# Rescheduling the attention-output prefetch, its high/low split and the stage-0 variance matmul in the trunk's output projection

A Trainium2 kernel in raw Bass, reviewed for correctness before it was run.

## The reference

~~~python
import math
import jax, jax.numpy as jnp
from jax import lax
import numpy as np
D_MODEL = 1024
BATCH = 1
SEQ = 1024
DEPTH = 2
DEC_BATCH = 8
DEC_SEQ = 1
PAST_LEN = 4096
PAGE_SIZE = 128
HEAD_DIM = 64
ROT_DIM = HEAD_DIM // 4
ROPE_THETA = 500000.0
DILATED_GROUPS = ((128, 1), (512, 4), (2048, 16))
N_GROUPS_A = len(DILATED_GROUPS)
N_HEADS_A = D_MODEL // HEAD_DIM
N_HEADS_B = D_MODEL // HEAD_DIM
N_KV_HEADS_B = 2
GQA_B = N_HEADS_B // N_KV_HEADS_B
WINDOW_B = 128
BLOCK_B = 128
D_FF = 2816
CONV_W = 3
N_MIXERS = 2
N_LAYERS_A = (DEPTH + 1) // 2
N_LAYERS_B = DEPTH // 2
ALPHA = (2.0 * DEPTH) ** 0.25
BETA = (8.0 * DEPTH) ** -0.25
LN_EPS = 1e-5
NEG_INF = -1e30
SCALE = 1.0 / math.sqrt(HEAD_DIM)
kernel_name = "hybrid_dilated_swa_sink_convffn_step"
def rope(x, pos):
    half = ROT_DIM // 2
    inv_freq = ROPE_THETA ** (-jnp.arange(half, dtype=jnp.float32) * 2.0 / ROT_DIM)
    ang = pos.astype(jnp.float32)[:, None] * inv_freq[None, :]
    ang = ang.reshape((ang.shape[0],) + (1,) * (x.ndim - 3) + (half,))
    cos, sin = jnp.cos(ang), jnp.sin(ang)
    x1, x2, rest = x[..., :half], x[..., half:ROT_DIM], x[..., ROT_DIM:]
    return jnp.concatenate([(x1 * cos - x2 * sin).astype(x.dtype),
                            (x2 * cos + x1 * sin).astype(x.dtype), rest], axis=-1)
def layer_norm(x, g, b):
    xf = x.astype(jnp.float32)
    mu = xf.mean(-1, keepdims=True)
    var = jnp.square(xf - mu).mean(-1, keepdims=True)
    return ((xf - mu) * lax.rsqrt(var + LN_EPS) * g + b).astype(x.dtype)
def band_pair(xb):
    prev = jnp.concatenate([jnp.zeros_like(xb[:, :1]), xb[:, :-1]], axis=1)
    return jnp.concatenate([prev, xb], axis=2)
def masked_softmax_lse(s, mask):
    s = jnp.where(mask, s, NEG_INF)
    m = s.max(axis=-1, keepdims=True)
    e = jnp.exp(s - m)
    den = e.sum(axis=-1, keepdims=True)
    return e / den, (m + jnp.log(den))[..., 0]
def sink_softmax(s, mask, sinks):
    sink = sinks.astype(jnp.float32).reshape((1, N_KV_HEADS_B, GQA_B) + (1,) * (s.ndim - 3))
    s = jnp.where(mask, s, NEG_INF)
    m = jnp.maximum(s.max(axis=-1, keepdims=True), sink)
    e = jnp.exp(s - m)
    return e / (e.sum(axis=-1, keepdims=True) + jnp.exp(sink - m))
def merge_by_denominator(outs, lses):
    o = jnp.stack(outs)
    w = jax.nn.softmax(jnp.stack(lses), axis=0)
    return jnp.sum(w[..., None] * o, axis=0)
def a_project(x, pos, w_qkv):
    B, T, _ = x.shape
    qkv = (x @ w_qkv).reshape(B, T, N_GROUPS_A, 3, N_HEADS_A, HEAD_DIM)
    return rope(qkv[:, :, :, 0], pos), rope(qkv[:, :, :, 1], pos), qkv[:, :, :, 2]
def dilated_band_attention(q, k, v, win, dil):
    B, S, H, Dh = q.shape
    band = win // dil
    L = S // dil
    nb = -(-L // band)
    Lp = nb * band
    def to_classes(t):
        t = t.reshape(B, L, dil, H, Dh).transpose(0, 2, 1, 3, 4).reshape(B * dil, L, H, Dh)
        return jnp.pad(t, ((0, 0), (0, Lp - L), (0, 0), (0, 0))).reshape(B * dil, nb, band, H, Dh)
    qb = to_classes(q)
    kk = band_pair(to_classes(k))
    vv = band_pair(to_classes(v))
    s = jnp.einsum('nbqhd,nbphd->nhbqp', qb, kk).astype(jnp.float32) * SCALE
    i = jnp.arange(band)[:, None]
    p = jnp.arange(2 * band)[None, :]
    dist = band + i - p
    blk = jnp.arange(nb)[:, None, None]
    mask = (dist >= 0) & (dist <= band) & ((blk > 0) | (p >= band))
    probs, lse = masked_softmax_lse(s, mask)
    o = jnp.einsum('nhbqp,nbphd->nbqhd', probs, vv)
    o = o.reshape(B, dil, Lp, H, Dh)[:, :, :L].transpose(0, 2, 1, 3, 4).reshape(B, S, H, Dh)
    lse = lse.transpose(0, 2, 3, 1).reshape(B, dil, Lp, H)[:, :, :L].transpose(0, 2, 1, 3).reshape(B, S, H)
    return o, lse
def mixer_a_prompt(x, pos, w_qkv, w_o):
    B, S, _ = x.shape
    q, k, v = a_project(x, pos, w_qkv)
    outs, lses, states = [], [], []
    for g, (win, dil) in enumerate(DILATED_GROUPS):
        o, lse = dilated_band_attention(q[:, :, g], k[:, :, g], v[:, :, g], win, dil)
        outs.append(o)
        lses.append(lse)
        keep = min(win, S)
        states.append(jnp.stack([k[:, S - keep:, g], v[:, S - keep:, g]], axis=1))
    y = merge_by_denominator(outs, lses).astype(x.dtype).reshape(B, S, N_HEADS_A * HEAD_DIM) @ w_o
    return y, states
def mixer_a_sample(x, pos, bufs, w_qkv, w_o):
    B, T, _ = x.shape
    q, k, v = a_project(x, pos, w_qkv)
    outs, lses, states = [], [], []
    for g, (win, dil) in enumerate(DILATED_GROUPS):
        buf = bufs[g]
        L = buf.shape[2]
        new_st = jnp.concatenate([buf[:, :, T:], jnp.stack([k[:, :, g], v[:, :, g]], axis=1)], axis=2)
        idx = L + jnp.arange(T)[:, None] - dil * jnp.arange(win // dil + 1)[None, :]
        valid = idx >= 0
        in_head = (idx < T)[None, None, :, :, None, None]
        g_head = buf[:, :, jnp.clip(idx, 0, T - 1)]
        g_tail = new_st[:, :, jnp.clip(idx - T, 0, L - 1)]
        kvg = jnp.where(in_head, g_head, g_tail)
        s = jnp.einsum('bthd,btkhd->bhtk', q[:, :, g], kvg[:, 0]).astype(jnp.float32) * SCALE
        probs, lse = masked_softmax_lse(s, valid[None, None])
        outs.append(jnp.einsum('bhtk,btkhd->bthd', probs, kvg[:, 1]))
        lses.append(lse.transpose(0, 2, 1))
        states.append(new_st)
    y = merge_by_denominator(outs, lses).astype(x.dtype).reshape(B, T, N_HEADS_A * HEAD_DIM) @ w_o
    return y, states
def b_project(x, pos, w_qkv, b_qkv):
    B, T, _ = x.shape
    qkv = x @ w_qkv + b_qkv
    nq = N_HEADS_B * HEAD_DIM
    nkv = N_KV_HEADS_B * HEAD_DIM
    q = rope(qkv[..., :nq].reshape(B, T, N_KV_HEADS_B, GQA_B, HEAD_DIM), pos)
    k = rope(qkv[..., nq:nq + nkv].reshape(B, T, N_KV_HEADS_B, HEAD_DIM), pos)
    v = qkv[..., nq + nkv:].reshape(B, T, N_KV_HEADS_B, HEAD_DIM)
    return q, k, v
def mixer_b_prompt(x, pos, w_qkv, b_qkv, sinks, w_o, b_o):
    B, S, _ = x.shape
    q, k, v = b_project(x, pos, w_qkv, b_qkv)
    nb = S // BLOCK_B
    qb = q.reshape(B, nb, BLOCK_B, N_KV_HEADS_B, GQA_B, HEAD_DIM)
    kk = band_pair(k.reshape(B, nb, BLOCK_B, N_KV_HEADS_B, HEAD_DIM))
    vv = band_pair(v.reshape(B, nb, BLOCK_B, N_KV_HEADS_B, HEAD_DIM))
    s = jnp.einsum('bnqhgd,bnphd->bhgnqp', qb, kk).astype(jnp.float32) * SCALE
    i = jnp.arange(BLOCK_B)[:, None]
    p = jnp.arange(2 * BLOCK_B)[None, :]
    dist = BLOCK_B + i - p
    blk = jnp.arange(nb)[:, None, None]
    mask = (dist >= 0) & (dist < WINDOW_B) & ((blk > 0) | (p >= BLOCK_B))
    probs = sink_softmax(s, mask, sinks)
    o = jnp.einsum('bhgnqp,bnphd->bnqhgd', probs, vv).astype(x.dtype).reshape(B, S, N_HEADS_B * HEAD_DIM)
    keep = min(WINDOW_B, S)
    return o @ w_o + b_o, jnp.stack([k[:, S - keep:], v[:, S - keep:]], axis=1)
def mixer_b_sample(x, pos, buf, w_qkv, b_qkv, sinks, w_o, b_o):
    B, T, _ = x.shape
    q, k, v = b_project(x, pos, w_qkv, b_qkv)
    L = buf.shape[2]
    kf = jnp.concatenate([buf[:, 0], k], axis=1)
    vf = jnp.concatenate([buf[:, 1], v], axis=1)
    s = jnp.einsum('bthgd,brhd->bhgtr', q, kf).astype(jnp.float32) * SCALE
    dist = L + jnp.arange(T)[:, None] - jnp.arange(L + T)[None, :]
    mask = (dist >= 0) & (dist < WINDOW_B)
    probs = sink_softmax(s, mask, sinks)
    o = jnp.einsum('bhgtr,brhd->bthgd', probs, vf).astype(x.dtype).reshape(B, T, N_HEADS_B * HEAD_DIM)
    return o @ w_o + b_o, jnp.stack([kf[:, T:], vf[:, T:]], axis=1)
def conv_ffn(x, prev, w_up, conv_w, conv_b, w_down):
    T = x.shape[1]
    gu = x @ w_up
    g, u = gu[..., :D_FF], gu[..., D_FF:]
    gfull = jnp.concatenate([prev.astype(g.dtype), g], axis=1)
    gc = conv_b + sum(conv_w[j] * gfull[:, j:j + T] for j in range(CONV_W))
    return (jax.nn.silu(gc) * u) @ w_down, gfull[:, T:]
def setup_inputs(seed: int = 0) -> dict:
    key = jax.random.key(seed)
    ks = jax.random.split(key, 24)
    f32 = jnp.float32
    def nrm(k, shape, scale):
        return jax.random.normal(k, shape, f32) * scale
    x_prompt = nrm(ks[0], (BATCH, SEQ, D_MODEL), 1.0)
    x_sample = nrm(ks[1], (DEC_BATCH, DEC_SEQ, D_MODEL), 1.0)
    cache_a1 = nrm(ks[2], (N_LAYERS_A, DEC_BATCH, 2, min(DILATED_GROUPS[0][0], PAST_LEN), N_HEADS_A, HEAD_DIM), 1.0)
    cache_a2 = nrm(ks[3], (N_LAYERS_A, DEC_BATCH, 2, min(DILATED_GROUPS[1][0], PAST_LEN), N_HEADS_A, HEAD_DIM), 1.0)
    cache_a3 = nrm(ks[4], (N_LAYERS_A, DEC_BATCH, 2, min(DILATED_GROUPS[2][0], PAST_LEN), N_HEADS_A, HEAD_DIM), 1.0)
    cache_b = nrm(ks[5], (N_LAYERS_B, DEC_BATCH, 2, min(WINDOW_B, PAST_LEN), N_KV_HEADS_B, HEAD_DIM), 1.0)
    state_ffn = nrm(ks[6], (DEPTH, DEC_BATCH, CONV_W - 1, D_FF), 1.0)
    wa = nrm(ks[7], (N_LAYERS_A, D_MODEL, N_GROUPS_A, 3, N_HEADS_A * HEAD_DIM), D_MODEL ** -0.5)
    w_qkv_a = (wa * jnp.array([1.0, 1.0, BETA], f32)[:, None]).reshape(N_LAYERS_A, D_MODEL, -1)
    w_o_a = nrm(ks[8], (N_LAYERS_A, N_HEADS_A * HEAD_DIM, D_MODEL), (N_HEADS_A * HEAD_DIM) ** -0.5 * BETA)
    col_scale_b = jnp.concatenate([jnp.ones(((N_HEADS_B + N_KV_HEADS_B) * HEAD_DIM,), f32),
                                   jnp.full((N_KV_HEADS_B * HEAD_DIM,), BETA, f32)])
    w_qkv_b = nrm(ks[9], (N_LAYERS_B, D_MODEL, (N_HEADS_B + 2 * N_KV_HEADS_B) * HEAD_DIM), D_MODEL ** -0.5) * col_scale_b
    b_qkv_b = nrm(ks[10], (N_LAYERS_B, (N_HEADS_B + 2 * N_KV_HEADS_B) * HEAD_DIM), 0.02)
    sinks_b = nrm(ks[11], (N_LAYERS_B, N_HEADS_B), 0.5)
    w_o_b = nrm(ks[12], (N_LAYERS_B, N_HEADS_B * HEAD_DIM, D_MODEL), (N_HEADS_B * HEAD_DIM) ** -0.5 * BETA)
    b_o_b = nrm(ks[13], (N_LAYERS_B, D_MODEL), 0.02)
    w_up = nrm(ks[14], (DEPTH, D_MODEL, 2 * D_FF), D_MODEL ** -0.5)
    conv_w = nrm(ks[15], (DEPTH, CONV_W, D_FF), 0.5)
    conv_b = nrm(ks[16], (DEPTH, D_FF), 0.02)
    w_down = nrm(ks[17], (DEPTH, D_FF, D_MODEL), D_FF ** -0.5 * BETA)
    ln_g = 1.0 + nrm(ks[18], (DEPTH, 2, D_MODEL), 0.02)
    ln_b = nrm(ks[19], (DEPTH, 2, D_MODEL), 0.02)
    return {"x_prompt": x_prompt, "x_sample": x_sample,
            "cache_a1": cache_a1, "cache_a2": cache_a2, "cache_a3": cache_a3,
            "cache_b": cache_b, "state_ffn": state_ffn,
            "w_qkv_a": w_qkv_a, "w_o_a": w_o_a,
            "w_qkv_b": w_qkv_b, "b_qkv_b": b_qkv_b, "sinks_b": sinks_b, "w_o_b": w_o_b, "b_o_b": b_o_b,
            "w_up": w_up, "conv_w": conv_w, "conv_b": conv_b, "w_down": w_down,
            "ln_g": ln_g, "ln_b": ln_b}
def reference(x_prompt, x_sample, cache_a1, cache_a2, cache_a3, cache_b, state_ffn,
              w_qkv_a, w_o_a, w_qkv_b, b_qkv_b, sinks_b, w_o_b, b_o_b,
              w_up, conv_w, conv_b, w_down, ln_g, ln_b):
    caches_a = (cache_a1, cache_a2, cache_a3)
    pos_p = jnp.arange(x_prompt.shape[1], dtype=jnp.int32)
    pos_s = PAST_LEN + jnp.arange(x_sample.shape[1], dtype=jnp.int32)
    xp, xs = x_prompt, x_sample
    new_a_p = [[] for _ in range(N_GROUPS_A)]
    new_a_s = [[] for _ in range(N_GROUPS_A)]
    new_b_p, new_b_s, new_f_p, new_f_s = [], [], [], []
    for i in range(DEPTH):
        j = i // N_MIXERS
        if i % N_MIXERS == 0:
            hp, st_p = mixer_a_prompt(xp, pos_p, w_qkv_a[j], w_o_a[j])
            hs, st_s = mixer_a_sample(xs, pos_s, [c[j] for c in caches_a], w_qkv_a[j], w_o_a[j])
            for g in range(N_GROUPS_A):
                new_a_p[g].append(st_p[g])
                new_a_s[g].append(st_s[g])
        else:
            hp, st_p = mixer_b_prompt(xp, pos_p, w_qkv_b[j], b_qkv_b[j], sinks_b[j], w_o_b[j], b_o_b[j])
            hs, st_s = mixer_b_sample(xs, pos_s, cache_b[j], w_qkv_b[j], b_qkv_b[j], sinks_b[j], w_o_b[j], b_o_b[j])
            new_b_p.append(st_p)
            new_b_s.append(st_s)
        xp = layer_norm(ALPHA * xp + hp, ln_g[i, 0], ln_b[i, 0])
        xs = layer_norm(ALPHA * xs + hs, ln_g[i, 0], ln_b[i, 0])
        zeros_prev = jnp.zeros((xp.shape[0], CONV_W - 1, D_FF), xp.dtype)
        fp, sp = conv_ffn(xp, zeros_prev, w_up[i], conv_w[i], conv_b[i], w_down[i])
        fs, ss = conv_ffn(xs, state_ffn[i], w_up[i], conv_w[i], conv_b[i], w_down[i])
        new_f_p.append(sp)
        new_f_s.append(ss)
        xp = layer_norm(ALPHA * xp + fp, ln_g[i, 1], ln_b[i, 1])
        xs = layer_norm(ALPHA * xs + fs, ln_g[i, 1], ln_b[i, 1])
    return (xp, xs,
            jnp.stack(new_a_p[0]), jnp.stack(new_a_s[0]),
            jnp.stack(new_a_p[1]), jnp.stack(new_a_s[1]),
            jnp.stack(new_a_p[2]), jnp.stack(new_a_s[2]),
            jnp.stack(new_b_p), jnp.stack(new_b_s),
            jnp.stack(new_f_p), jnp.stack(new_f_s))
_drawn_inputs = setup_inputs
def setup_inputs(seed=0):
    import zlib
    import numpy as np
    out = dict(_drawn_inputs(seed))
    spreads = {}
    factors = {'sinks_b': 25.268, 'b_o_b': 3.823, 'conv_b': 8.0}
    for name, (base, spread) in spreads.items():
        noise = np.random.default_rng([zlib.crc32(name.encode()), seed]).standard_normal(out[name].shape)
        drawn = base * np.exp(spread * noise) if base else spread * noise
        out[name] = __import__('jax').numpy.asarray(drawn.astype(out[name].dtype))
    for name, factor in factors.items():
        out[name] = (out[name] * factor).astype(out[name].dtype)
    return out
~~~

## The kernel before

This version passed the check below.

Parts that the change does not touch are left out, as marked.

~~~python
import math
from contextlib import ExitStack
import numpy as np
import concourse.bass as bass
from concourse import mybir
F32 = mybir.dt.float32
F32R = mybir.dt.float32r
ALU = mybir.AluOpType
ACT = mybir.ActivationFunctionType
AX_X = mybir.AxisListType.X
P = 128
D = 1024
SEQ = 1024
NS = 8
T = SEQ + NS
PAST = 4096
HD = 64
NH = D // HD
ROT = HD // 4
THETA = 500000.0
GROUPS = ((128, 1), (512, 4), (2048, 16))
NG = len(GROUPS)
DIL = [d for _, d in GROUPS]
NKV_B = 2
GQA_B = NH // NKV_B
DFF = 2816
ALPHA = (2.0 * 2) ** 0.25
LN_EPS = 1e-5
SCALE = 1.0 / math.sqrt(HD)
BIG = 1e30
KT = D // P
PAIRS = NH // 2
QT = SEQ // P
FT = DFF // P
CHUNKS = ((0, 352), (352, 352), (704, T - 704))
NCH = len(CHUNKS)
CW = 352
KEYS = 128
# ... lines 39 to 48 left out
def semaphore(nc, name, sems):
    sems.append(nc.alloc_semaphore(name))
# ... lines 51 to 83 left out
SUPER = QT // 2
CHUNKS_AT = ((0, 1, 2), (3, 4), (5, 6), (7, 8))
SPLIT_AT = {0: 1, 1: 2, 3: 3}
TURNED_AT = ((0,), (1, 2), (3, 4), (5,))
# ... lines 88 to 95 left out
def mixer_a(nc, x_hi, x_lo, dram, s_roll):
    ctx = ExitStack()
    sems = []
    with ctx:
        def sb(name, shape, dt=F32):
            return ctx.enter_context(nc.sbuf_tensor("a_" + name, shape, dt))
        def ps(name):
            return ctx.enter_context(nc.psum_tensor("a_" + name, [P, 512], F32))
        def sem(name):
            return semaphore(nc, "a_" + name, sems)
# ... lines 106 to 131 left out
        with ExitStack() as lent:
            def sb_lent(name, shape, dt=F32R):
                return lent.enter_context(nc.sbuf_tensor("a_" + name, shape, dt))
# ... lines 135 to 160 left out
        RD = len(ring)
# ... lines 162 to 194 left out
        NI = PAIRS * NG
        NB = NI * 3
        NU = NI * SUPER
# ... lines 198 to 855 left out
                pe.wait_ge(s_dn, 1)
                for half in range(2):
                    for g in range(NG):
                        dst = gb[1][:, g * PAIRS * NS:(g + 1) * PAIRS * NS].rearrange("p (m s) -> p m s", s=NS)
                        last = pe.matmul(dst[:, :, 4 * half:4 * half + 4], sel_h, dn[:, half, g], start=True, stop=True)
                last.then_inc(s_dfin, 1)
            def gather_heads(half):
                pe.wait_ge(s_dom, half + 1)
                dst = pv_bank[:, 0:PAIRS * NS].rearrange("p (m s) -> p m s", s=NS)
                for m in range(PAIRS):
                    last = pe.matmul(dst[:, m, 4 * half:4 * half + 4], om[half][:, m * P:(m + 1) * P], sel_b,
                                     start=True, stop=True)
                if half:
                    last.then_inc(s_dfin, 1)
            steps(body)
            turn_probs(0)
            value_four(0)
            value_four(1)
            for j in (0, 1):
                spread_factors(PAIRS, j)
            turn_probs(1)
            spread_own()
            value_four(2)
            for j in (2, 3):
                spread_factors(PAIRS, j)
            value_four(3)
            gather_heads(0)
            for j in (4, 5):
                spread_factors(PAIRS, j)
            value_four(4)
            for j in (6, 7):
                spread_factors(PAIRS, j)
            value_four(5)
            gather_heads(1)
UP_BLOCKS = 2 * FT
DOWN_PIECES = (8, 8, 6)
FFN_BLOCKS = UP_BLOCKS + KT * len(DOWN_PIECES)
N_BLOCKS = NCH * (KT + FFN_BLOCKS)
N_STAGES = 2 * NCH
RING = 3
AHEAD = (0, 3, 2)
MEAN_AT, VAR_AT = (0, 0, 4), (1, 0, 4)
RES_LAG = (0, 0, 2, 0, 0, 0)
ROWS_AT = NCH * KT + UP_BLOCKS + 4
def trunk_slots(layer):
    slots = [("o", c, m, 0) for c in range(NCH) for m in range(KT)]
    for c in range(NCH):
        slots += [(kind, c, m, j) for m in range(FT) for j, kind in enumerate("gu")]
        slots += [("d", c, m, j) for m in range(KT) for j in range(len(DOWN_PIECES))]
    if layer == 0:
        slots += [("p", 0, i, 0) for i in range(len(AHEAD))]
    return slots
def stage_of(kind, c):
    return c if kind == "o" else NCH + c
def stage_end(stage):
    return KT * (stage + 1) if stage < NCH else NCH * KT + FFN_BLOCKS * (stage - NCH + 1)
NORM = [("mean", 0, 0), ("center", 0, 0), ("square", 0, 0)]
NORM += [x for k in (1, 2, 3) for x in (("center", k, k), ("square", k, k), ("add", k, k + 1))]
NORM += [("fold", 0, 5), ("var", 0, 6), ("dev", 0, 6), ("inverse", 0, 6)]
NORM += [x for k in range(4) for x in (("scale", k, 7 + k), ("high", k, 7 + k), ("affine", k, 8 + k), ("low", k, 9 + k))]
NORM.sort(key=lambda x: x[2])
LAST = [("mean", 0)] + [(x, k) for x in ("center", "square") for k in range(4)] + [("add", k) for k in (1, 2, 3)]
LAST += [("fold", 0), ("var", 0), ("dev", 0), ("inverse", 0)] + [(x, k) for x in ("scale", "high", "affine", "low") for k in range(4)]
def norm_block(stage, what, at):
    end = stage_end(stage)
    if what == "mean":
        return end + 2 + (10 if stage == 2 else 0)
    if stage == 0:
        return end + 2 + at
    if what == "affine":
        at += 0.5
    return (26, 50)[stage - 1] + int(2 * at) if stage < NCH else end + 2 + int(2 * at)
def norm_steps(b):
    for stage in range(N_STAGES - 1):
        for what, k, at in NORM:
            if norm_block(stage, what, at) == b:
                yield stage, what, k
def mixer_b_constants(zb):
    views, at = {}, 0
    flat = zb[:, :, :].rearrange("p m c -> p (m c)")
    for name, size in (("cos", T), ("sin", T), ("mask", 2 * P), ("ident", P), ("nsink", NH), ("bias", 3 + PAIRS)):
        views[name] = flat[:, at:at + size]
        at += size
    return views
def trunk(nc, x_hi, x_lo, banks, ring, zb, dram, layer):
    ctx = ExitStack()
    sems = []
    final = layer == 1
    slots = trunk_slots(layer)
    n_blocks = len(slots)
    with ctx:
        def sb(name, shape, dt=F32):
            return ctx.enter_context(nc.sbuf_tensor(f"t{layer}_" + name, shape, dt))
        def sem(name):
            return semaphore(nc, f"t{layer}_" + name, sems)
        g_bank, u_bank, z_bank, mean_bank, var_bank = banks[0:2], banks[2:4], banks[4:6], banks[6], banks[7]
        biased = layer == 1
        h_hi = sb("h_hi", [P, FT, CW], F32R)
        h_lo = sb("h_lo", [P, FT, CW], F32R)
        raw, w_hi, w_lo = ring
        z = [zb, sb("z", [P, KT, CW])]
        sq2 = sb("sq2", [P, 2, CW])
        sq = sb("sq", [P, 2, CW])
        sums = sb("sums", [P, CW])
        sums2 = sb("sums2", [P, 2, CW])
        rstd = sb("rstd", [P, CW])
        gbuf = sb("gbuf", [P, 2, CW + 2])
        acc = sb("acc", [P, 3, CW])
        hist = sb("hist", [P, FT, 2])
        gtail = sb("gtail", [P, FT, 2 + NS])
        state = sb("state", [P, FT, 2, NS])
        taps = sb("taps", [P, FT, 4])
        ln = sb("ln", [P, 2, 2, KT])
        bias = sb("bias", [P, KT])
        mean_w = sb("mean_w", [P, P])
        eps = sb("eps", [P, 1])
        s_const, s_bias, s_ohi, s_olo, s_set, s_next = (sem(x) for x in ("const", "bias", "ohi", "olo", "set", "next"))
        o_in = [sem(f"o_in{i}") for i in range(4)]
        w_in = [sem(f"w_in{i}") for i in range(RING)]
        s_whi, s_blk = sem("whi"), sem("blk")
        s_wlo = [sem("wlo_pool"), sem("wlo_dve")]
        s_ze, s_zx, s_z, s_add, s_rows = (sem(x) for x in ("ze", "zx", "z", "add", "rows"))
        s_gev, s_hist, s_save, s_cv, s_conv, s_silu, s_mul, s_hhi, s_hlo = (
            sem(x) for x in ("gev", "hist", "save", "cv", "conv", "silu", "mul", "hhi", "hlo"))
        s_mean, s_zc, s_sq, s_red, s_var, s_sd, s_rstd, s_norm, s_xhi, s_y, s_yodd, s_ln, s_out = (
            sem(x) for x in ("mean", "zc", "sq", "red", "var", "sd", "rstd", "norm", "xhi", "y", "yodd", "lnd", "out"))
        def unit(c, m):
            return FT * c + m
        def z_index(kind, c, m):
            return KT * stage_of(kind, c) + m
        def out_bank(kind, c, m):
            return banks[z_index(kind, c, m) % 6] if kind == "o" else z_bank[m % 2]
        def before_in_bank(kind, c, m):
            return z_index(kind, c, m) - (6 if kind == "o" else 2)
        def block_of(kind, c, m, j):
            if kind == "o":
                return KT * c + m
            base = NCH * KT + FFN_BLOCKS * c
            return base + (UP_BLOCKS + 3 * m + j if kind == "d" else 2 * m + j)
        def pieces(b):
            kind, c, m, j = slots[b]
            return DOWN_PIECES[j] if kind == "d" else KT
        def tile_before(b):
            if b <= 0:
                return None
            kind, c, m, j = slots[b - 1]
            return (kind, c, m) if kind == "o" or (kind == "d" and j == 2) else None
        def tile_due(b):
            for lag in (0, 2):
                tile = tile_before(b - lag)
                if tile and RES_LAG[stage_of(*tile[:2])] == lag:
                    yield tile
        def stored(stage):
            return final and stage >= NCH
        def o_part(c, q):
            n = CHUNKS[c][1]
            stage = (h_hi, h_lo)[q // 2][:, 16 + 2 * (q % 2):18 + 2 * (q % 2), 0:n]
            a = 8 * (c % 2) + 2 * q
            return f32(stage), h_hi[:, a:a + 2, 0:n], h_lo[:, a:a + 2, 0:n]
        def squared(stage, k, n):
            buf = (acc, sq2)[k - 2] if stage == N_STAGES - 1 and k > 1 else sq
            return buf[:, 0:2, 0:n]
        def two(ap, k, n):
            return ap[:, 2 * k:2 * k + 2, 0:n]
        ctx.callback(clear, nc, sems)
        block = ctx.enter_context(nc.Block())
        @block.sync
        def _(sp):
            def source(kind, m, j):
                if kind == "o":
                    return dram["w_o"][m]
                if kind in "gu":
                    return dram["w_up"][2 * m + j]
                if kind == "p":
                    return dram["w_b"][AHEAD[m]]
                return dram["w_down"][3 * m + j]
            def load_o(c, q):
                off, n = CHUNKS[c]
                need(sp, s_olo, 4 * (c - 1) + q + 1)
                sp.dma_start(o_part(c, q)[0],
                             dram["o_scr"].rearrange("(m p) t -> p m t", p=P)[:, 2 * q:2 * q + 2, off:off + n]
                             ).then_inc(o_in[q], 16)
            def load_w(b):
                kind, c, m, j = slots[b]
                n = pieces(b) * P
                if b >= RING:
                    need(sp, s_wlo[b % 2 if RING % 2 == 0 else 1 - b % 2], (b - RING) // 2 + 1)
                sp.dma_start(raw[:, b % RING, 0:n], source(kind, m, j)[:, 0:n]).then_inc(w_in[b % RING], 16)
            load_w(0)
            for q in range(4):
                load_o(0, q)
            if biased:
                sp.dma_start(bias[:, :], dram["bias_o"]).then_inc(s_bias, 16)
            for b in range(1, n_blocks):
                kind, c, m, j = slots[b]
                load_w(b)
                if b == 3:
                    for dst, name in ((state[:, :, :, :], "state"), (taps[:, :, :], "taps"), (ln[:, :, :, :], "ln")):
                        sp.dma_start(dst, dram[name][layer]).then_inc(s_const, 16)
                if kind == "o" and m == 5 and c + 1 < NCH:
                    for q in range(4):
                        load_o(c + 1, q)
                if stored(stage_of("d", c - 1)) and kind == "g" and m == 14:
                    store_y = c - 1
                    off, n = CHUNKS[store_y]
                    need(sp, s_y, KT * (NCH + store_y + 1))
                    sp.dma_start(dram["yT"].rearrange("(m p) t -> p m t", p=P)[:, :, off:off + n],
                                 z[(NCH + store_y) % 2][:, :, 0:n]).then_inc(s_out, 16)
            if not final:
                views = mixer_b_constants(zb)
                sp.wait_ge(s_blk, N_BLOCKS)
                for part, name in (("cos", "cos"), ("sin", "sin"), ("mask", "mask_b"), ("ident", "ident"), ("bias", "bias_b")):
                    sp.dma_start(views[part], dram[name]).then_inc(s_next, 16)
                sp.dma_start(views["nsink"], dram["sinks"].partition_broadcast(P)).then_inc(s_next, 16)
            need(sp, s_save, NCH * FT)
            sp.dma_start(dram["gT"][layer], gtail[:, :, :]).then_inc(s_out, 16)
            if final:
                off, n = CHUNKS[NCH - 1]
                for k in range(KT // 2):
                    need(sp, s_y, KT * (N_STAGES - 1) + k + 1)
                    need(sp, s_yodd, k + 1)
                    sp.dma_start(two(dram["yT"].rearrange("(m p) t -> p m t", p=P)[:, :, off:off + n], k, n),
                                 two(z[(N_STAGES - 1) % 2], k, n)).then_inc(s_out, 16)
            need(sp, s_out, 16 * (1 + NCH - 1 + KT // 2 if final else 1))
            if not final:
                sp.wait_ge(s_next, 16 * 6)
        @block.scalar
        def _(act):
            def split(b):
                cols = slice(0, pieces(b) * P)
                act.wait_ge(w_in[b % RING], 16 * (b // RING + 1))
                need(act, s_blk, b - RING + 1)
                act.copy(w_hi[:, b % RING, cols], raw[:, b % RING, cols]).then_inc(s_whi, 1)
            def split_o(c, q):
                src, hi, _ = o_part(c, q)
                act.wait_ge(o_in[q], 16 * (c + 1))
                act.copy(hi, src).then_inc(s_ohi, 1)
            def add_bias(b, c, m):
                n = CHUNKS[c][1]
                need(act, s_blk, b)
                act.activation(out_bank("o", c, m)[:, 0:n], out_bank("o", c, m)[:, 0:n], ACT.Identity,
                               bias=bias[:, m:m + 1]).then_inc(s_ze, 1)
            def silu(c, m):
                n = CHUNKS[c][1]
                act.wait_ge(s_conv, unit(c, m) + 1)
                act.activation(acc[:, unit(c, m) % 3, 0:n], acc[:, unit(c, m) % 3, 0:n], ACT.Silu).then_inc(s_silu, 1)
            def high_h(c, m):
                n = CHUNKS[c][1]
                act.wait_ge(s_mul, unit(c, m) + 1)
                act.copy(h_hi[:, m, 0:n], acc[:, unit(c, m) % 3, 0:n]).then_inc(s_hhi, 1)
            def gate_rows(b, c, m):
                n = CHUNKS[c][1]
                act.wait_ge(s_blk, b)
                need(act, s_conv, unit(c, m) - 1)
                need(act, s_save, unit(c, m) - 1)
                act.copy(gbuf[:, m % 2, 2:2 + n], g_bank[m % 2][:, 0:n]).then_inc(s_gev, 1)
            def squares(stage, k):
                n, zz = CHUNKS[stage % NCH][1], z[stage % 2]
                act.wait_ge(s_zc, 4 * stage + k + 1)
                if k == 0:
                    need(act, s_red, 4 * stage)
                    need(act, s_var, stage)
                    act.activation(sums2[:, :, 0:n], two(zz, k, n), ACT.Square).then_inc(s_sq, 1)
                else:
                    if stage == N_STAGES - 1 and k == 2:
                        act.wait_ge(s_hlo, NCH * FT)
                    need(act, s_red, 4 * stage + (0 if stage == N_STAGES - 1 else k - 1))
                    act.activation(squared(stage, k, n), two(zz, k, n), ACT.Square).then_inc(s_sq, 1)
            def deviation(stage):
                n = CHUNKS[stage % NCH][1]
                act.wait_ge(s_var, stage + 1)
                need(act, s_norm, 4 * stage)
                act.activation(rstd[:, 0:n], var_bank[:, 0:n], ACT.Sqrt, bias=eps[:, 0:1]).then_inc(s_sd, 1)
            def high_x(stage, k):
                (off, n), part = CHUNKS[stage % NCH], stage // NCH
                act.wait_ge(s_norm, 4 * stage + k + 1)
                for m in (2 * k, 2 * k + 1):
                    if stored(stage) and stage == N_STAGES - 1 and m % 2:
                        continue
                    if stored(stage):
                        act.activation(z[stage % 2][:, m, 0:n], z[stage % 2][:, m, 0:n], ACT.Identity,
                                       scale=ln[:, part, 0, m:m + 1], bias=ln[:, part, 1, m:m + 1]).then_inc(s_y, 1)
                    else:
                        act.activation(x_hi[:, m, off:off + n], z[stage % 2][:, m, 0:n], ACT.Identity,
                                       scale=ln[:, part, 0, m:m + 1], bias=ln[:, part, 1, m:m + 1]).then_inc(s_xhi, 1)
            def norm(stage, what, k):
                if what == "square":
                    squares(stage, k)
                if what == "dev":
                    deviation(stage)
                if what == "high":
                    high_x(stage, k)
            split(0)
            for q in range(4):
                split_o(0, q)
            split(1)
            if biased:
                act.wait_ge(s_bias, 16)
            for b in range(n_blocks):
                kind, c, m, j = slots[b]
                if b + 2 < n_blocks:
                    split(b + 2)
                if biased and tile_before(b) and tile_before(b)[0] == "o":
                    add_bias(b, *tile_before(b)[1:])
                if kind == "o" and m == 6 and c + 1 < NCH:
                    for q in range(4):
                        split_o(c + 1, q)
                if kind == "g" and m > 1:
                    high_h(c, m - 2)
                if kind == "u":
                    gate_rows(b, c, m)
                    if m > 0:
                        silu(c, m - 1)
                if kind == "d" and m == 0 and j == 0:
                    silu(c, FT - 1)
                    high_h(c, FT - 2)
                if kind == "d" and m == 0 and j == 1:
                    high_h(c, FT - 1)
                if b == 8:
                    act.wait_ge(s_const, 48)
                for stage, what, k in norm_steps(b):
                    norm(stage, what, k)
            for what, k in LAST:
                norm(N_STAGES - 1, what, k)
        @block.gpsimd
        def _(pool):
            pool.memset(hist[:, :, :], 0.0).then_inc(s_set, 1)
            pool.memset(mean_w[:, :], 1.0 / D).then_inc(s_set, 1)
            pool.memset(eps[:, :], LN_EPS).then_inc(s_set, 1)
            def split(b):
                cols = slice(0, pieces(b) * P)
                pool.wait_ge(s_whi, b + 1)
                pool.tensor_tensor(w_lo[:, b % RING, cols], raw[:, b % RING, cols],
                                   f32(w_hi[:, b % RING, cols]), ALU.subtract).then_inc(s_wlo[0], 1)
            def add_z(kind, c, m):
                if m == 0:
                    return
                stage = stage_of(kind, c)
                zi, n, zp = z_index(kind, c, m), CHUNKS[c][1], stage % 2
                pool.wait_ge(s_z, zi + 1)
                if m == 1:
                    need(pool, s_mean, stage)
                else:
                    pool.wait_ge(s_add, 7 * stage + m - 1)
                first = z[zp][:, 0, 0:n] if m == 1 else sums[:, 0:n]
                pool.tensor_tensor(sums[:, 0:n], first, z[zp][:, m, 0:n], ALU.add).then_inc(s_add, 1)
            def low_h(c, m):
                n = CHUNKS[c][1]
                pool.wait_ge(s_hhi, unit(c, m) + 1)
                pool.tensor_tensor(h_lo[:, m, 0:n], acc[:, unit(c, m) % 3, 0:n], f32(h_hi[:, m, 0:n]),
                                   ALU.subtract).then_inc(s_hlo, 1)
            def norm(stage, what, k):
                n, zp, part = CHUNKS[stage % NCH][1], stage % 2, stage // NCH
                if what == "affine" and stored(stage) and stage == N_STAGES - 1:
                    m = 2 * k + 1
                    pool.wait_ge(s_norm, 4 * stage + k + 1)
                    pool.tensor_scalar(z[zp][:, m, 0:n], z[zp][:, m, 0:n], ln[:, part, 0, m:m + 1],
                                       ln[:, part, 1, m:m + 1], ALU.mult, ALU.add).then_inc(s_yodd, 1)
                if what == "affine" and not stored(stage):
                    for m in (2 * k, 2 * k + 1):
                        pool.wait_ge(s_xhi, KT * stage + m + 1)
                        pool.tensor_scalar(z[zp][:, m, 0:n], z[zp][:, m, 0:n], ln[:, part, 0, m:m + 1],
                                           ln[:, part, 1, m:m + 1], ALU.mult, ALU.add).then_inc(s_y, 1)
            split(0)
            for b in range(n_blocks):
                kind, c, m, j = slots[b]
                if kind == "g" and m > 1:
                    low_h(c, m - 2)
                if kind == "d" and m == 0 and j == 0:
                    low_h(c, FT - 2)
                if b % 2 == 0 and b + 2 < N_BLOCKS:
                    split(b + 2)
                for tile in tile_due(b):
                    add_z(*tile)
                if b % 2 == 0 and N_BLOCKS <= b + 2 < n_blocks:
# ... lines 1231 to 1257 left out
        def _(dve):
            def split(b):
                cols = slice(0, pieces(b) * P)
                dve.wait_ge(s_whi, b + 1)
                dve.tensor_tensor(w_lo[:, b % RING, cols], raw[:, b % RING, cols],
                                  f32(w_hi[:, b % RING, cols]), ALU.subtract).then_inc(s_wlo[1], 1)
            def split_o(c, q):
                src, hi, lo = o_part(c, q)
                dve.wait_ge(s_ohi, 4 * c + q + 1)
# ... lines 1267 to 1305 left out
                chain(c, m, 1, ins)
                dve.scalar_tensor_tensor(out=a, in0=gbuf[:, mp, 2:2 + k], scalar=tap(m, 2), in1=a,
                                         op0=ALU.mult, op1=ALU.add).then_inc(s_conv, 1)
            def gate(b, c, m):
                n, a = CHUNKS[c][1], acc[:, unit(c, m) % 3, :]
                dve.wait_ge(s_blk, b)
                dve.wait_ge(s_silu, unit(c, m) + 1)
                dve.tensor_tensor(a[:, 0:n], a[:, 0:n], u_bank[m % 2][:, 0:n], ALU.mult).then_inc(s_mul, 1)
            def center(stage, k):
                n = CHUNKS[stage % NCH][1]
                zz = two(z[stage % 2], k, n)
                dve.wait_ge(s_mean, stage + 1)
                dve.tensor_tensor(zz, zz, mean_bank[:, 0:n].unsqueeze(1).broadcast_to((P, 2, n)),
                                  ALU.subtract).then_inc(s_zc, 1)
            def add_squares(stage, k):
                n = CHUNKS[stage % NCH][1]
                dve.wait_ge(s_sq, 4 * stage + k + 1)
                need(dve, s_red, 4 * stage + k - 1)
                dve.tensor_tensor(sums2[:, :, 0:n], sums2[:, :, 0:n], squared(stage, k, n), ALU.add).then_inc(s_red, 1)
            def fold_squares(stage):
                n = CHUNKS[stage % NCH][1]
                dve.wait_ge(s_red, 4 * stage + 3)
                dve.tensor_tensor(sums2[:, 0, 0:n], sums2[:, 0, 0:n], sums2[:, 1, 0:n], ALU.add).then_inc(s_red, 1)
            def inverse(stage):
                n = CHUNKS[stage % NCH][1]
                dve.wait_ge(s_sd, stage + 1)
                dve.reciprocal(rstd[:, 0:n], rstd[:, 0:n]).then_inc(s_rstd, 1)
            def scale(stage, k):
                n = CHUNKS[stage % NCH][1]
                zz = two(z[stage % 2], k, n)
                dve.wait_ge(s_rstd, stage + 1)
                dve.tensor_tensor(zz, zz, rstd[:, 0:n].unsqueeze(1).broadcast_to((P, 2, n)),
                                  ALU.mult).then_inc(s_norm, 1)
            def low_x(stage, k):
                off, n = CHUNKS[stage % NCH]
                dve.wait_ge(s_y, KT * stage + 2 * k + 2)
                dve.tensor_tensor(two(x_lo[:, :, off:off + n], k, n), two(z[stage % 2], k, n),
                                  f32(two(x_hi[:, :, off:off + n], k, n)), ALU.subtract).then_inc(s_ln, 1)
            def norm(stage, what, k):
                if what == "center":
                    center(stage, k)
                if what == "add":
                    add_squares(stage, k)
                if what == "fold":
                    fold_squares(stage)
                if what == "inverse":
                    inverse(stage)
                if what == "scale":
                    scale(stage, k)
                if what == "low" and not stored(stage):
                    low_x(stage, k)
            def sample_rows():
                taps_of = lambda i: taps[:, :, i].unsqueeze(2).broadcast_to((P, FT, NS))
                old, new = state[:, :, 0, :], state[:, :, 1, :]
                dve.tensor_tensor(old, old, taps_of(0), ALU.mult).then_inc(s_rows, 1)
                dve.wait_ge(s_rows, 1)
                dve.tensor_tensor(old, old, taps_of(3), ALU.add)
                dve.tensor_tensor(new, new, taps_of(1), ALU.mult).then_inc(s_rows, 1)
                dve.wait_ge(s_rows, 2)
                dve.tensor_tensor(old, old, new, ALU.add).then_inc(s_rows, 1)
                dve.wait_ge(s_rows, 3)
            for q in range(4):
                split_o(0, q)
            split(1)
            for b in range(n_blocks):
                kind, c, m, j = slots[b]
                if b % 2 == 1 and b + 2 < n_blocks:
                    split(b + 2)
                if kind == "o" and m == 6 and c + 1 < NCH:
                    for q in range(4):
                        split_o(c + 1, q)
                if kind == "u":
                    convolve(c, m)
                    if m > 0:
                        gate(b - 1, c, m - 1)
                if kind == "d" and m == 0 and j == 0:
                    gate(b, c, FT - 1)
                if b == 8:
                    dve.wait_ge(s_const, 48)
                if b == ROWS_AT:
                    sample_rows()
                for stage, what, k in norm_steps(b):
                    norm(stage, what, k)
                for tile in tile_due(b):
                    residual(*tile)
            if final:
                residual("d", NCH - 1, KT - 1)
            for what, k in LAST:
                norm(N_STAGES - 1, what, k)
        @block.tensor
        def _(pe):
            def keep_busy(n):
                for _ in range(n):
                    pe.matmul(var_bank[:, 0:CW], x_hi[:, 0, 0:P], x_hi[:, 1, 0:CW], start=True, stop=True)
            keep_busy(30)
            def operands(b):
                kind, c, m, j = slots[b]
                off, n = CHUNKS[c]
                if kind == "o":
                    if m == 0 and c > 0:
                        pe.wait_ge(s_olo, 4 * c + 4)
                    need(pe, s_z, before_in_bank(kind, c, m) + 1)
                    return out_bank(kind, c, m), h_hi[:, 8 * (c % 2):8 * (c % 2) + 8, 0:n], h_lo[:, 8 * (c % 2):8 * (c % 2) + 8, 0:n]
                if kind == "g":
                    if m == 0:
                        pe.wait_ge(s_ln, 4 * (c + 1))
                    need(pe, s_gev, unit(c, m) - 1)
                    if c == 0 and m < 2:
                        pe.wait_ge(s_z, NCH * KT - 6 + m + 1)
                    return g_bank[m % 2], x_hi[:, :, off:off + n], x_lo[:, :, off:off + n]
                if kind == "u":
                    need(pe, s_mul, unit(c, m) - 1)
                    if c == 0 and m < 2:
                        pe.wait_ge(s_z, NCH * KT - 4 + m + 1)
                    return u_bank[m % 2], x_hi[:, :, off:off + n], x_lo[:, :, off:off + n]
                k0, nk = KT * j, DOWN_PIECES[j]
                if m == 0:
                    pe.wait_ge(s_hlo, FT * c + k0 + nk)
                if j == 0:
                    need(pe, s_z, before_in_bank(kind, c, m) + 1)
                return z_bank[m % 2], h_hi[:, k0:k0 + nk, 0:n], h_lo[:, k0:k0 + nk, 0:n]
            def multiply(b):
                kind, c, m, j = slots[b]
                n, nk, wp = CHUNKS[c][1], pieces(b), b % RING
                first, last_block = kind != "d" or j == 0, kind != "d" or j == 2
                pe.wait_ge(s_wlo[b % 2], b // 2 + 1)
                out, xh, xl = operands(b)
                for kt in range(nk):
                    if b == 0 and kt % 2 == 0:
                        pe.wait_ge(s_olo, kt // 2 + 1)
                    cols = slice(kt * P, (kt + 1) * P)
                    last = product(pe, out[:, 0:n], w_hi[:, wp, cols], w_lo[:, wp, cols], xh[:, kt], xl[:, kt],
                                   first and kt == 0, last_block and kt == nk - 1)
                last.then_inc(s_blk, 1)
            def project_ahead(b):
                i, wp = slots[b][2], b % RING
                pe.wait_ge(s_wlo[b % 2], b // 2 + 1)
                for c in range(2):
                    off, n = CHUNKS[c]
                    if i == 2:
                        pe.wait_ge(s_z, N_STAGES * KT - 1 + c)
                    for kt in range(KT):
# ... lines 1448 to 1452 left out
                        if (i, c, kt) == VAR_AT:
                            norm(N_STAGES - 1, "var")
                last.then_inc(s_blk, 1)
            def norm(stage, what):
                n = CHUNKS[stage % NCH][1]
                if what == "mean":
# ... lines 1459 to 1462 left out
                    pe.matmul(mean_bank[:, 0:n], mean_w[:, :], sums[:, 0:n], start=True, stop=True).then_inc(s_mean, 1)
                if what == "var":
                    pe.wait_ge(s_red, 4 * (stage + 1))
                    need(pe, s_sd, stage)
# ... lines 1467 to 1476 left out
def mixer_b(nc, x_hi, x_lo, banks, ring, zb, dram):
    ctx = ExitStack()
    sems = []
    with ctx:
        def sb(name, shape, dt=F32):
            return ctx.enter_context(nc.sbuf_tensor("b_" + name, shape, dt))
        def sem(name):
            return semaphore(nc, "b_" + name, sems)
# ... lines 1485 to 1547 left out
        NBLK = 3 + PAIRS
        PER = QT // 2
        NSTEP = PAIRS * PER
        K0, Q0, V, K1 = range(4)
        WEIGHTS = AHEAD + (1,) + tuple(range(4, NBLK))
        FIRST = ((V, 2), (K0, 2), (Q0, 2), (K1, 0), (K1, 1), (K1, 2))
        LEAD = len(FIRST)
        TURNS = [(K0, 0), (Q0, 0), (K0, 1), (Q0, 1), (K0, 2), (Q0, 2)] + [(b, ch) for b in range(K1, NBLK) for ch in range(3)]
        HELD = (0, 2, 1, 3)
        READY = (2, 4, 6, 6)
        EARLY = 9
        PART = 3 * 3 * KT // PER
# ... lines 1560 to 2085 left out
ROLLS = 4 * (4 * (8 + 3)) + 2
def build(nc, dram):
    x_hi = nc.alloc_sbuf_tensor("x_hi", [P, KT, T], F32R)
    x_lo = nc.alloc_sbuf_tensor("x_lo", [P, KT, T], F32R)
    s_roll = nc.alloc_semaphore("rolled")
    mixer_a(nc, x_hi, x_lo, dram, s_roll)
    banks = [nc.alloc_psum_tensor(f"bank{i}", [P, 512], F32) for i in range(8)]
    ring = [nc.alloc_sbuf_tensor(name, [P, RING, KT * P], dt) for name, dt in (("raw", F32), ("w_hi", F32R), ("w_lo", F32R))]
    zb = nc.alloc_sbuf_tensor("zb", [P, KT, CW], F32)
# ... lines 2095 to 2147 left out
def lay_out(x_prompt, x_sample, cache_a1, cache_a2, cache_a3, cache_b, state_ffn, w_qkv_a, w_o_a, w_qkv_b,
# ... lines 2149 to 2165 left out
    ins["sink_rows"] = np.tile(np.pad(sinks_b[0], (0, 32 - NH)), 4)[:, None]
# ... lines 2167 to 2179 left out
OUTPUTS = {
# ... lines 2181 to 2183 left out
SCRATCH = {"st_scr": (96, P), "o_scr": (D, T)}
def kernel(**inputs):
# ... lines 2186 to 2189 left out
    dram = {k: nc.dram_tensor(k, v.shape, F32, kind="ExternalInput").ap() for k, v in ins.items()}
    dram.update({k: nc.dram_tensor(k, s, F32, kind="ExternalOutput").ap() for k, s in OUTPUTS.items()})
    dram.update({k: nc.dram_tensor(k, s, F32, kind="Internal").ap() for k, s in SCRATCH.items()})
# ... lines 2193 to 2211 left out
~~~

## The change

The trunk's output projection reads attention output in three column chunks, staging each through spare slots of `h_hi` and `h_lo` before splitting it into high and low parts. The change requests the next chunk at the first tile of the current one. It also spreads the four splits over tiles 2 to 5 instead of bunching them at tile 6, so Scalar and Vector have no burst just before the chunk boundary. The stage-0 variance matmul moves one block later so the tensor engine is less likely to wait for the folded squares.

~~~diff
--- before.py
+++ after.py
@@ -920,9 +920,9 @@
     end = stage_end(stage)
     if what == "mean":
         return end + 2 + (10 if stage == 2 else 0)
     if stage == 0:
-        return end + 2 + at
+        return end + 2 + at + (1 if what == "var" else 0)
     if what == "affine":
         at += 0.5
     return (26, 50)[stage - 1] + int(2 * at) if stage < NCH else end + 2 + int(2 * at)
 def norm_steps(b):
@@ -1051,9 +1051,9 @@
                 load_w(b)
                 if b == 3:
                     for dst, name in ((state[:, :, :, :], "state"), (taps[:, :, :], "taps"), (ln[:, :, :, :], "ln")):
                         sp.dma_start(dst, dram[name][layer]).then_inc(s_const, 16)
-                if kind == "o" and m == 5 and c + 1 < NCH:
+                if kind == "o" and m == 0 and c + 1 < NCH:
                     for q in range(4):
                         load_o(c + 1, q)
                 if stored(stage_of("d", c - 1)) and kind == "g" and m == 14:
                     store_y = c - 1
@@ -1156,11 +1156,10 @@
                 if b + 2 < n_blocks:
                     split(b + 2)
                 if biased and tile_before(b) and tile_before(b)[0] == "o":
                     add_bias(b, *tile_before(b)[1:])
-                if kind == "o" and m == 6 and c + 1 < NCH:
-                    for q in range(4):
-                        split_o(c + 1, q)
+                if kind == "o" and 2 <= m < 6 and c + 1 < NCH:
+                    split_o(c + 1, m - 2)
                 if kind == "g" and m > 1:
                     high_h(c, m - 2)
                 if kind == "u":
                     gate_rows(b, c, m)
@@ -1370,11 +1369,10 @@
             for b in range(n_blocks):
                 kind, c, m, j = slots[b]
                 if b % 2 == 1 and b + 2 < n_blocks:
                     split(b + 2)
-                if kind == "o" and m == 6 and c + 1 < NCH:
-                    for q in range(4):
-                        split_o(c + 1, q)
+                if kind == "o" and 2 <= m < 6 and c + 1 < NCH:
+                    split_o(c + 1, m - 2)
                 if kind == "u":
                     convolve(c, m)
                     if m > 0:
                         gate(b - 1, c, m - 1)
~~~

## The check

The check is the build for the chip, then a run in the instruction-level simulator with its race detector on. The run must end, and the outputs must be finite and agree with the reference within bounds. The ways it can end:

A. it passes
B. a data race: two accesses to the same memory (SBUF, PSUM or DRAM) that nothing orders, a PSUM bank conflict among them
C. a semaphore race: a wait that different increments can meet, or an increment or clear that is not ordered with a wait and can change what the wait sees
D. deadlock or hang: instructions wait on each other for ever, whether the build finds the cycle, the simulator stops, or the run times out
E. NaN or inf turns up in an output or on the way
F. wrong values: finite, but they differ from the reference by more than the check allows
G. a read of memory that was never written or still holds another tile's data, or an access out of bounds
H. the build refuses the kernel: no space, an operand or instruction that the hardware rules do not allow, or a check of the builder such as low-precision accumulation
I. the chip stops the program with an error

## The review, before the run

**Order of the prefetch on the sync queue (least trusted).** `trunk_slots` begins with `("o", c, m, 0)` for c in 0..2 and m in 0..7, so block 0 is ("o", 0, 0), block 8 is ("o", 1, 0) and block 16 is ("o", 2, 0). The sync program peels block 0: it runs `load_w(0)`, then `load_o(0, q)` four times, then `for b in range(1, n_blocks)`. The new guard inside that loop is `kind == "o" and m == 0 and c + 1 < NCH`.

- For c = 0 the guard matches only b = 0, which the loop never visits. The old `m == 5` matched b = 5.
- For c = 1 it matches b = 8 and issues `load_o(2, q)`.
- For c = 2, `c + 1 < NCH` is false.

So `load_o(1, q)` is never issued. No peeled copy replaces it, and the hunk offsets show no other edit to the sync program.

**Counts on `o_in[q]`.** `load_o` is the only visible incrementer, 16 per transfer. Before `load_o(2, q)`, each `o_in[q]` has received only `load_o(0, q)`, so it stands at 16. Scalar's loop does start at b = 0. At b = 2 (c = 0, m = 2) it runs `split(4)` and then `split_o(1, 0)`, whose `act.wait_ge(o_in[q], 16 * (c + 1))` asks for 32.

The only later increment is `load_o(2, 0)`. That is guarded by `need(sp, s_olo, 4 * (c - 1) + q + 1)`, which is 5. `s_olo` reaches 5 only through Vector's `split_o(1, 0)`. That waits for `s_ohi` at 5, which comes from the Scalar copy that is stuck. The cycle is closed.

**Where each engine stops in layer 0.**
- Scalar stops at `o_in[0] >= 32` in b = 2, having split weights 0 to 4.
- Vector stops at b = 2 on `s_ohi >= 5`.
- Sync gets through `load_w(7)`. `load_w(8)` needs block 5's low part, `s_wlo[1] >= 3`, which needs `split(5)` on Scalar. Sync therefore does not even reach `load_o(2, 0)`.
- The tensor engine can finish blocks 0 to 4, then waits for block 5's weights.
- GpSimd waits for `s_z` from Vector's residual or for a later `s_whi`.

Nothing in this region can release any of them. It matches the first cause of kernel hangs in the Trainium skill's page "Debugging Trainium Hangs", a semaphore wait that cannot be satisfied.

**Reuse of h_hi/h_lo halves.** Chunk 2 overwrites slots 0..7, which the chunk-0 matmuls read. At b = 10 Scalar first runs `split(12)`, which needs `s_blk` at 10, so blocks 0 to 7 are done. Vector's low write follows through `s_ohi`. Moving the split from m = 6 to m = 2 is safe here.

**Staging slots 16..19.** The `s_olo` guard in `load_o` still orders the DMA overwrite behind both readers. High comes before low, and low increments `s_olo`. Safe.

**Split order across engines.** Scalar and Vector both issue q = 0..3 in order at m = 2..5, so `s_ohi` and `s_olo` counts stay aligned with `4 * c + q + 1`. The tensor wait `s_olo >= 4 * c + 4` at m = 0 would be met if the loads existed.

**Variance shift.** Stage 0 `var` moves from block 16 to 17, while `dev` and `inverse` stay at 16. Scalar blocks on `s_var` at b = 16, but it has already split weights 17 and 18. Vector split weight 17 at b = 15. Block 17 needs `s_z >= 12`, and tile 11's residual is due at b = 12. The fold is at b = 15. The tensor engine can therefore reach `var`, so this edit adds no cycle.

**Shapes, dtypes, space, numerics.** No allocation, access pattern, dtype or arithmetic changes. The wait on `o_in` stops any read of stale staging data, so the missing load shows as a stall and not as wrong numbers.

Chances: A 2, B 1, C 1, D 94, E 0, F 1, G 1, H 0, I 0.

Forecast: D

## The result

The version deadlocked.

~~~text
DeadlockException: Deadlock detected!
simulate(): machine quiescent with 54 timeline(s) still parked — deadlock:
  core 0 I-15809: parked on SemWait { wait: SyncWait { sync_type: semaphore, id: 117, ant_name: Some("t0_wlo_dve"), wait_mode: sem_ge_imm, wait_value: Some(3), wait_reg: None }, receive_overhead_ns: 0 }
  core 0 I-16296: parked on SemWait { wait: SyncWait { sync_type: semaphore, id: 107, ant_name: Some("t0_o_in0"), wait_mode: sem_ge_imm, wait_value: Some(32), wait_reg: None }, receive_overhead_ns: 8 }
  core 0 I-16298: parked on DeviceAcquire { device: Engine { engine: Activation, component: WAIT_STAGE }, role: OTHER, parts: DeviceParts { mask: 65535, mode: 0 } }
  core 0 I-17691: parked on SemWait { wait: SyncWait { sync_type: semaphore, id: 120, ant_name: Some("t0_z"), wait_mode: sem_ge_imm, wait_value: Some(2), wait_reg: None }, receive_overhead_ns: 35 }
  core 0 I-17693: parked on DeviceAcquire { device: Engine { engine: Pool, component: WAIT_STAGE }, role: OTHER, parts: DeviceParts { mask: 65535, mode: 0 } }
  core 0 I-18662: parked on SemWait { wait: SyncWait { sync_type: semaphore, id: 103, ant_name: Some("t0_ohi"), wait_mode: sem_ge_imm, wait_value: Some(5), wait_reg: None }, receive_overhead_ns: 7 }
  core 0 I-18664: parked on DeviceAcquire { device: Engine { engine: DVE, component: WAIT_STAGE }, role: OTHER, parts: DeviceParts { mask: 65535, mode: 0 } }
  core 0 I-18666: parked on DeviceAcquire { device: Engine { engine: DVE, component: WAIT_STAGE }, role: OTHER, parts: DeviceParts { mask: 65535, mode: 0 } }
  core 0 I-18668: parked on DeviceAcquire { device: Engine { engine: DVE, component: WAIT_STAGE }, role: OTHER, parts: DeviceParts { mask: 65535, mode: 0 } }
  core 0 I-18670: parked on DeviceAcquire { device: Engine { engine: DVE, component: WAIT_STAGE }, role: OTHER, parts: DeviceParts { mask: 65535, mode: 0 } }
  core 0 I-18672: parked on DeviceAcquire { device: Engine { engine: DVE, component: WAIT_STAGE }, role: OTHER, parts: DeviceParts { mask: 65535, mode: 0 } }
  core 0 I-18674: parked on DeviceAcquire { device: Engine { engine: DVE, component: WAIT_STAGE }, role: OTHER, parts: DeviceParts { mask: 65535, mode: 0 } }
  core 0 I-18676: parked on DeviceAcquire { device: Engine { engine: DVE, component: WAIT_STAGE }, role: OTHER, parts: DeviceParts { mask: 65535, mode: 0 } }
  core 0 I-18678: parked on DeviceAcquire { device: Engine { engine: DVE, component: WAIT_STAGE }, role: OTHER, parts: DeviceParts { mask: 65535, mode: 0 } }
  core 0 I-18686: parke
~~~

## The repair

A later version passed the same check. Against the failing version:

~~~diff
--- before.py
+++ after.py
@@ -1046,19 +1046,19 @@
                 load_o(0, q)
             if biased:
                 sp.dma_start(bias[:, :], dram["bias_o"]).then_inc(s_bias, 16)
             for b in range(1, n_blocks):
                 kind, c, m, j = slots[b]
                 load_w(b)
                 if b == 3:
                     for dst, name in ((state[:, :, :, :], "state"), (taps[:, :, :], "taps"), (ln[:, :, :, :], "ln")):
                         sp.dma_start(dst, dram[name][layer]).then_inc(s_const, 16)
-                if kind == "o" and m == 0 and c + 1 < NCH:
+                if kind == "o" and m == 1 and c + 1 < NCH:
                     for q in range(4):
                         load_o(c + 1, q)
                 if stored(stage_of("d", c - 1)) and kind == "g" and m == 14:
                     store_y = c - 1
                     off, n = CHUNKS[store_y]
                     need(sp, s_y, KT * (NCH + store_y + 1))
                     sp.dma_start(dram["yT"].rearrange("(m p) t -> p m t", p=P)[:, :, off:off + n],
                                  z[(NCH + store_y) % 2][:, :, 0:n]).then_inc(s_out, 16)
             if not final:
~~~

## Why

**Fault.** The sync queue never issues the attention-output load for chunk 1. Its program peels block 0: it runs `load_w(0)`, then `load_o(0, q)` for four q, and then `for b in range(1, n_blocks):`. The changed guard inside that loop is `if kind == "o" and m == 0 and c + 1 < NCH:`.

`trunk_slots` puts ("o", 0, 0) at b = 0, ("o", 1, 0) at b = 8 and ("o", 2, 0) at b = 16. For c = 0 the guard is true only at b = 0, which the loop skips. For c = 1 it is true at b = 8 and issues `load_o(2, q)`. For c = 2 it is false. The old `m == 5` matched b = 5 and b = 13, both inside the loop.

**Places in code order.**
- Scalar, b = 2: `split(4)`, then `split_o(1, 0)`, which waits for `o_in[0]` at 16 * (1 + 1) = 32. The semaphore stands at 16 from `load_o(0, 0)`.
- Vector, b = 2: `split_o(1, 0)`, which waits for `s_ohi` at 4 * 1 + 0 + 1 = 5. This comes before the residual of tile ("o", 0, 1) in the same trip and before `split(5)` at b = 3.
- GpSimd, b = 2: `split(4)` goes through, since `s_whi` is 5. Then `add_z` for tile 1 waits for `s_z` at 2.
- Sync, b = 8: `load_w(8)` waits for `s_wlo[1]` at (8 - 3) // 2 + 1 = 3. Only after it comes `load_o(2, 0)`, the next increment of `o_in[0]`.

**Who waits for whom.** Scalar waits for a load that only sync's b = 8 trip could replace. Sync waits there for Vector's `split(5)`. Vector stands one trip earlier, waiting for Scalar's copy. Even past `load_w(8)`, `load_o(2, 0)` needs `s_olo` at 5, which is Vector's chunk-1 split again.

The tool prints these values: `t0_o_in0` at 32, `t0_ohi` at 5, `t0_z` at 2 and `t0_wlo_dve` at 3. The last fits sync's `load_w(8)` and also the tensor engine's `multiply(5)`, which waits for 5 // 2 + 1 = 3. The printed line names no engine. Its number is below those of the other printed lines, and the sync program is written first, so it is probably sync. The printed text breaks off, so any separate line for the tensor engine is not visible.

**Repair.** One line changes, `m == 0` to `m == 1`. The guard now matches b = 1 and b = 9, both visited. At b = 1, `load_o(1, q)` needs `s_olo` at q + 1. Vector's `split_o(0, q)` calls before its loop give that, and they depend only on loads already issued. At b = 9, `load_o(2, q)` needs `s_olo` at q + 5, given by Vector's splits at b = 2 to 5. Each `o_in[q]` then climbs 16, 32, 48, one step per chunk, as `16 * (c + 1)` expects. This supplies the missing transfer, so it is a cure and removes no check.

**Not involved.** The splits spread over `2 <= m < 6` and the later stage-0 `var` block are unchanged in the version that passed, so neither is wrong in itself. The earlier splits only bring the stall forward to b = 2. With splits still at m = 6, the wait for 32 would have been equally unmet (not run).

**Not settled.** No run isolates each hunk, and no timing is shown, so nothing says whether the schedule became faster.

## On a chip

The same hang would be expected on a chip, because the transfer is missing from the instruction stream and the wait for 32 has no reachable increment that can meet it. This rests on the code and on the Trainium skill's page "Debugging Trainium Hangs", which lists an unsatisfiable set of semaphore waits as a cause of hangs; no chip run is shown.

## The review in hindsight

The review was right, in letter and in cause. The deciding step was to list which values of b satisfy the new guard and compare them with the loop's start: "For c = 0 the guard matches only b = 0, which the loop never visits." It then closed the escape route by showing that `load_o(2, 0)` needs `s_olo` at 5 and that sync would stop earlier still, at `load_w(8)` on `s_wlo[1] >= 3`. The tool printed both the 32 on `t0_o_in0` and a 3 on `t0_wlo_dve`.

One point was left looser than the code allows. For GpSimd it said "or for a later `s_whi`". Scalar runs `split(4)` before its stuck `split_o(1, 0)`, so `s_whi` is 5 and GpSimd's own `split(4)` passes. The wait must be `s_z` at 2, as printed. This did not affect the forecast.

## What to carry to other kernels

When a change moves the trip at which a loop issues a load, list the trips that satisfy the new guard and check that every engine's loop visits them; a loop that starts at 1 because its first trip is peeled loses a guard that means trip 0. Then count one issue per consumer wait: here three chunk waits of 16, 32 and 48 had only two loads on each semaphore. Check the producer and consumer loops separately, since they may begin at different trips.
